# A change to a kernel

A Trainium2 kernel in raw Bass. Each change is traced through the code before it is run; then its result is given, and at the end why.

## The inputs

From the reference program:

~~~python
D_MODEL = 1024
BATCH = 1
SEQ = 512
DEPTH = 2
CHUNK = 64
N_EVEN = (DEPTH + 1) // 2
N_ODD = DEPTH // 2
EPS = 1e-6
POOL_WIDTH = D_MODEL // 2
POOL_WINDOWS = (2, 4, 8, 16)
POOL_N_GROUPS = len(POOL_WINDOWS)
POOL_GROUP = POOL_WIDTH // POOL_N_GROUPS
ATT_HEAD_DIM = 64
ATT_HEADS = (D_MODEL // 2) // ATT_HEAD_DIM
ATT_WIDTH = ATT_HEADS * ATT_HEAD_DIM
ATT_PREV_CHUNKS = 8
REL_CLIP = 256
MIX_IN = POOL_WIDTH + 3 * ATT_WIDTH
MIX_OUT = POOL_WIDTH + ATT_WIDTH
SSM_EXPAND = 2
SSM_D_INNER = SSM_EXPAND * D_MODEL
SSM_HEAD_DIM = 64
SSM_HEADS = SSM_D_INNER // SSM_HEAD_DIM
SSM_GROUPS = 8
SSM_HEADS_PER_GROUP = SSM_HEADS // SSM_GROUPS
SSM_D_STATE = 128
SSM_D_CONV = 4
SSM_CONV_DIM = SSM_D_INNER + 2 * SSM_GROUPS * SSM_D_STATE
SSM_IN = SSM_D_INNER + SSM_CONV_DIM + SSM_HEADS
DT_MIN = 0.001
DT_MAX = 0.1
MOE_GROUPS = 4
MOE_EXPERTS_PER_GROUP = 8
MOE_EXPERTS = MOE_GROUPS * MOE_EXPERTS_PER_GROUP
MOE_TOP_K = 2
MOE_D_FF = D_MODEL // 8
CTX_LEN = 256
GRID_W = 64
def setup_inputs(seed=0):
    out = dict(first_inputs(seed))
    for name, value in second_inputs(seed + 1).items():
        if name != "x":
            out[name + "_2"] = value
    return out
def setup_inputs(seed=0):
    import zlib
    import numpy as np
    out = dict(_drawn_inputs(seed))
    spreads = {}
    factors = {'rel_bias': 3.024,
     'ssm_conv_b': 3.513,
     'moe_b_group': 4.255,
     'moe_b_expert': 4.02,
     'cf_conv_b_2': 8.0,
     'cf_ln_b_2': 8.0,
     'att_sink_2': 8.0}
    for name, (base, spread) in spreads.items():
        noise = np.random.default_rng([zlib.crc32(name.encode()), seed]).standard_normal(out[name].shape)
        drawn = base * np.exp(spread * noise) if base else spread * noise
        out[name] = jnp.asarray(drawn.astype(out[name].dtype))
    for name, factor in factors.items():
        out[name] = (out[name] * factor).astype(out[name].dtype)
    return out
~~~

## The kernel

This version passes the check below. Parts that the changes do not touch are left out, as marked.

~~~python
from contextlib import ExitStack, contextmanager
import concourse.bass as bass
from concourse import mybir
F32 = mybir.dt.float32
ALU = mybir.AluOpType
ACT = mybir.ActivationFunctionType
AX = mybir.AxisListType.X
P = 128
S = 512
L = 256
D = 1024
KD = D // P
# ... lines 13 to 60 left out
        self.eng, self.key, self.sems, self.old, self.new = eng, key, sems, old, new
# ... lines 62 to 65 left out
    def step(self, name=None):
        return self._bump(self.key, 1, name)
# ... lines 68 to 70 left out
        at = (key, self.loop_name, book[key])
# ... lines 72 to 77 left out
    def _value(self, at, lag=0):
# ... lines 79 to 85 left out
    def at(self, name, lag=0):
        return self._value(self.old[name], lag) if self.old else 1
    def own(self):
        return self._value(self.last)
# ... lines 90 to 105 left out
        self.lane, self.n, self.l, self.parts, self.cut = lane, 0, 0, [], None
# ... lines 107 to 126 left out
        self.cut = self.n
# ... lines 128 to 134 left out
def program(nc, a, out, upto, old, new):
    ctx = ExitStack()
    with ctx:
# ... lines 138 to 144 left out
        xT = sb("xT", [P, KD, S])
        cT = sb("cT", [P, KD, L])
        hT = sb("hT", [P, KD, S + L])
# ... lines 148 to 154 left out
        rstd = scratch[:, 2 * (S + L):3 * (S + L)]
# ... lines 156 to 165 left out
        h_dram = [nc.dram_tensor(f"h_dram_{l}", [S, D], F32).ap() for l in range(2)]
# ... lines 167 to 173 left out
        tensor_done, scalar_done, vector_done, gpsimd_done = (
# ... lines 175 to 178 left out
        rw_landed, rb_landed, small_landed = sems("rw"), sems("rb"), sems("small")
# ... lines 180 to 182 left out
        route_c_landed, h_rows_stored = sems("route_c"), sems("h_rows_stored")
# ... lines 184 to 191 left out
        def V(name, j=0, n=1):
            r = VEC[name] + j
            return vec[:, r:r + n]
# ... lines 195 to 198 left out
        def col(name, j=0, n=1, rows=P):
            o, w = col_at[name]
            assert j + n <= w
            return cols[0:rows, o + j:o + j + n]
# ... lines 203 to 233 left out
        QUAD_MOE = (4, 8)
# ... lines 235 to 238 left out
        def stage_on(n):
            return upto >= n
# ... lines 241 to 262 left out
        h_tok = arena[:, 0:4 * D].rearrange("p (a b) -> p a b", b=D)
# ... lines 264 to 276 left out
        logitT = scan_one
# ... lines 278 to 288 left out
        rw = mE.take(8, 36)
        rb = mE.take(1)
# ... lines 291 to 308 left out
        ctx_kept = part_sum.rearrange("p a n -> p (a n)")
        CTX_FIRST = [("att_k", 0), ("att_v", 0), ("att_q", 0)]
# ... lines 311 to 485 left out
        def jobname(*x):
            return ("job",) + x
# ... lines 488 to 511 left out
        def _(eng):
# ... lines 513 to 516 left out
            def job(*name):
                name = jobname(*name)
                if pe.loop_name is None:
                    if st["kept"] and name[1] == "quad":
                        b = BANKS - 1
                    else:
                        if st["kept"] and st["j"] % BANKS == BANKS - 1:
                            st["j"] += 1
                        b = st["j"] % BANKS
                        st["j"] += 1
                    if b in held:
                        eng.wait_ge(pe.doer(("free",) + held[b]), pe.at(("free",) + held[b]))
                else:
                    l = st["l"]
                    b = (st["j"] + l) % BANKS
                    st["l"] += 1
                    if b in st["in"]:
                        eng.wait_ge(pe.doer(("free",) + st["in"][b]), pe.at(("free",) + st["in"][b]))
                    else:
                        last = old.get(("lastjobs", pe.loop_name), {})
                        if b in last:
                            eng.wait_ge(pe.doer(("free",) + last[b]), pe.at(("free",) + last[b], lag=1))
                    st["in"][b] = name
                held[b] = name
                new[("bank", name)] = b
                return psum[:, b, :], ("full",) + name
# ... lines 543 to 618 left out
            def quad_part(q, kp):
                if kp == 0:
                    quads[q] = job("quad", q)
                    eng.wait_ge(vector_done, pe.at("csilu"))
                b, full = quads[q]
                ws = [take() for _ in range(4)]
                for kk in range(2):
                    k = 2 * kp + kk
                    for j in range(4):
                        w = ws[j][0].rearrange("p k n -> p (k n)")[:, S * kk:S * kk + S]
                        mm = nc.tensor.matmul(b[32 * j:32 * j + 32, :], csilu[:, int(q >= 6), k, :], w,
                                              start=(k == 0), stop=(k == KD - 1), skip_group_check=True)
                mm.then_inc(tensor_done, pe.step([w_[1] for w_ in ws] + ([full] if kp == 3 else [])))
# ... lines 632 to 639 left out
            def norm_sum(name, src_n=KD, c=False, x=True):
                bx = job("ss", name, "x") if x else None
                bc = job("ss", name, "c") if c else None
                if name in SUMMED:
                    eng.wait_ge(vector_done, pe.at(("sq_sum", name)))
                    mm = nc.tensor.matmul(bx[0][:, :], ones[:, :], rstd[:, 0:S], start=True, stop=True)
                    if c:
                        mm.then_inc(tensor_done, pe.step(bx[1]))
                        mm = nc.tensor.matmul(bc[0][:, 0:L], ones[:, :], rstd[:, S:S + L], start=True, stop=True)
                    mm.then_inc(tensor_done, pe.step(bc[1] if c else bx[1]))
                    return
                for k in range(src_n):
                    eng.wait_ge(scalar_done, pe.at(("sq", name, k)))
                    if x:
                        mm = nc.tensor.matmul(bx[0][:, :], ones[:, :], square[:, k % 2, 0:S],
                                              start=(k == 0), stop=(k == src_n - 1))
                        if k == src_n - 1 and c:
                            mm.then_inc(tensor_done, pe.step(bx[1]))
                    if c:
                        mm = nc.tensor.matmul(bc[0][:, 0:L], ones[:, :], square[:, k % 2, S:S + L],
                                              start=(k == 0), stop=(k == src_n - 1))
                    last = [("sq_used", name, k)]
                    if k == src_n - 1:
                        last.append(bc[1] if c else bx[1])
                    mm.then_inc(tensor_done, pe.step(last))
# ... lines 665 to 670 left out
            for k in range(KD):
                b, full = job("xT", k)
# ... lines 673 to 677 left out
            def ctx_column(n, c, w, k0, k1, used=None):
                if k0 == 0:
                    ctx_jobs[n, c] = job(n, 0, c, "c")
                b, full = ctx_jobs[n, c]
                for k in range(k0, k1):
# ... lines 683 to 712 stand in the diff
                            eng.wait_ge(ctx_w_landed, 48)
# ... lines 714 to 736 stand in the diff
                b, full = job("pairs", l)
                eng.wait_ge(vector_done, pe.at(("in_lane", l)))
                eng.wait_ge(vector_done, pe.at(("in_block", l)))
# ... lines 740 to 746 stand in the diff
                    mm = nc.tensor.matmul(b[:, 0:STEPS], in_lane[:, q, :], in_weight[:, q, :], start=(q == 0), stop=(q == 7))
                mm.then_inc(tensor_done, pe.step(full))
                def rows_T(i):
                    eng.wait_ge(rows_landed[i % DEEP], pe.at(("rows", l, i)))
                    for half in range(2):
                        b, full = job("rowsT", l, i, half)
                        for j in range(4):
                            k = 4 * half + j
# ... lines 755 to 852 left out
                sums, st_ = pair_sum_tile(g, n), "A" if g == "A" else "ssm"
# ... lines 854 to 909 left out
            def scoresA(h):
                po, c = 64 * (h % 2), h // 2
# ... lines 912 to 924 left out
            for h in range(8):
# ... lines 926 to 938 left out
                po = 64 * (h % 2)
                for t in range(4):
                    mm = nc.tensor.matmul(b[po:po + 64, t * P:S], vTok[:, t, 64 * h:64 * h + 64],
# ... lines 942 to 948 left out
            for c in range(8):
                if c % 2 == 0:
                    quad_part(3, c // 2)
# ... lines 952 to 960 stand in the diff
                b, full = job("dt")
                for k in range(KD):
                    eng.wait_ge(vector_done, pe.at(("h", "n1_1", k)))
                    mm = nc.tensor.matmul(b[0:32, :], w[0][:, k, 0:32], hT[:, k, 0:S], start=(k == 0), stop=(k == 7))
                mm.then_inc(tensor_done, pe.step([full, w[1]]))
                quad_part(6, 0)
                for n in SSM_IN[0:2]:
                    linear(("ssm", 0, n), lambda k: hT[:, k, :])
# ... lines 969 to 1026 left out
                def out_part(c, k0, k1):
                    if c not in outs:
                        outs[c] = (*job("outM", c, "x"), [take(), take()])
                    b, full, ws = outs[c]
                    for k in range(k0, k1):
                        if k0 == 14 or c >= 3:
                            eng.wait_ge(vector_done, pe.at(("yn", 15)))
                        elif c == 0 and k % 2 == 0:
                            eng.wait_ge(vector_done, pe.at(("yn", k + 1)))
                        mm = nc.tensor.matmul(b, ws[k // 8][0][:, k % 8, :], yT[:, k, :], start=(k == 0), stop=(k == 15))
                    if k1 == 16:
                        mm.then_inc(tensor_done, pe.step([full, ws[0][1], ws[1][1]]))
                out_part(0, 0, 14)
                ssm_y(7, 0)
                out_part(1, 0, 14)
                ssm_y(7, 1)
                out_part(2, 0, 7)
                norm_sum(("g", 7), src_n=2)
                out_part(2, 7, 14)
                for c in range(3):
                    out_part(c, 14, 16)
                for c in range(3, 8):
                    if c == 4:
                        b, full = job("ss", ("b2", 0), "c")
                        for k in range(KD):
# ... lines 1052 to 1064 stand in the diff
                for l in range(2 if upto > 6 else 1):
                    cx = l == 0
                    h_ = lambda k: hT[:, k, :]
                    if l:
                        norm_sum(("b2", l), c=True)
# ... lines 1070 to 1255 left out
        def _(eng):
# ... lines 1257 to 1268 left out
            def quad_put(q, kp):
                for kind, l, b in QUADS[q]:
                    put(a[kind][l][2 * P * kp:2 * P * (kp + 1), S * b:S * (b + 1)].rearrange("(k p) n -> p k n", p=P),
                        dst=lambda s: s.rearrange("p k n -> p (k n)").rearrange("p (k n) -> p k n", k=2))
# ... lines 1273 to 1288 left out
                            eng.wait_ge(tensor_done, sp.at(("full",) + (jobname("ssm", 7, "z1", "x") if l else jobname("cT", KD - 1))))
                    elif e == 2:
                        eng.wait_ge(tensor_done, sp.at(("full",) + jobname("out" + "AM"[l], 0, "x")))
                    elif e == 4:
                        eng.wait_ge(tensor_done, sp.at(("full",) + jobname("quad", QUAD_MOE[l])))
                    elif e == 5:
                        eng.wait_ge(tensor_done, sp.at(("full",) + jobname("h_tok", l, 3, 1)))
# ... lines 1296 to 1330 left out
            if stage_on(2):
                moe(0)
            if stage_on(3):
                w = a["ssm_w_in"][0]
                put(block8(w, 6144, 32), dst=lambda s: s[:, :, 0:32])
                for g in range(8):
                    for n in SSM_IN:
                        if g == 0 and n in QUAD_SSM:
                            quad_put(6, QUAD_SSM[n])
                        put(block8(w, ssm_col(g, n)))
                        if g and n in ("C", "x1", "z1") and (g, "Cxz".index(n[0])) in QUAD_PAIR:
                            quad_put(*QUAD_PAIR[g, "Cxz".index(n[0])])
# ... lines 1343 to 1350 stand in the diff
                    for k2 in range(2):
                        put(a["ssm_w_out"][0][1024 * k2:1024 * (k2 + 1), c * P:(c + 1) * P]
                            .rearrange("(k p) n -> p k n", p=P))
            if stage_on(4):
                moe(1)
            if stage_on(6):
# ... lines 1357 to 1378 left out
        def _(eng):
            ac = Count(eng, "scalar_done", sems, old, new)
            def act(out_, in_, f, bias=0.0, scale=1.0, **kw):
                if bias == 0.0 and f != ACT.Copy:
                    bias = col("zero", rows=out_.shape[0]) if out_.start_partition() == 0 else bias0(out_)
                return nc.scalar.activation(out_, in_, f, bias=bias, scale=scale, **kw)
# ... lines 1385 to 1390 left out
            def evac(job_, out_, n=S, rows=None, name=None):
                j = jobname(*job_)
                eng.wait_ge(ac.doer(("full",) + j), ac.at(("full",) + j))
                b = bank(j)
                src = b[:, 0:n] if rows is None else b[rows[0]:rows[1], 0:n]
                copy(out_, src).then_inc(scalar_done, ac.step([("free",) + j] + ([name] if name else [])))
            def tanh_half(job_, out_, n=S, name=None):
                j = jobname(*job_)
                eng.wait_ge(tensor_done, ac.at(("full",) + j))
                act(out_, bank(j)[:, 0:n], ACT.Tanh, scale=0.5).then_inc(scalar_done, ac.step(name))
            def squares(name, src, wait, n=KD, ctxs=None, first=0):
                for k in range(first, first + n):
                    wait(k)
                    prev = sq_state["hist"]
                    if len(prev) >= 2:
                        eng.wait_ge(ac.doer(("sq_used",) + prev[-2]), ac.at(("sq_used",) + prev[-2]))
                    if n == 1 and prev:
                        eng.wait_ge(ac.doer(("sq_used",) + prev[-1]), ac.at(("sq_used",) + prev[-1]))
                    prev.append((name, k))
                    if ctxs is not None:
                        act(square[:, k % 2, S:S + L], ctxs(k), ACT.Square).then_inc(scalar_done, ac.step())
                    act(square[:, k % 2, 0:S], src(k), ACT.Square).then_inc(scalar_done, ac.step(("sq", name, k)))
# ... lines 1413 to 1426 left out
                    eng.wait_ge(tensor_done, ac.at(("full",) + j))
# ... lines 1428 to 1456 left out
            def quad_out(q):
                if q:
                    eng.wait_ge(tensor_done, ac.at(("full",) + jobname("turn", QUAD_ORDER[QUAD_ORDER.index(q) - 1])))
                evac(("quad", q), quad_rows, name=("quad_rows", q))
# ... lines 1461 to 1495 left out
                eng.wait_ge(tensor_done, ac.at(("full",) + j))
# ... lines 1497 to 1507 left out
            for h in range(8):
                for t in range(4):
                    j = jobname("ptA", h, t)
                    eng.wait_ge(tensor_done, ac.at(("full",) + j))
                    if h >= 1:
                        eng.wait_ge(tensor_done, ac.at(("full",) + jobname("oA", h - 1)))
# ... lines 1514 to 1517 left out
                po = 64 * (h % 2)
                evac(("oA", h), aT[po:po + 64, 4 + h // 2, :], rows=(po, po + 64), name=("oA_c", h))
            if stage_on(2):
                router_load(0)
# ... lines 1522 to 1534 stand in the diff
                if l:
                    for i, (n, c) in enumerate(CTX_FIRST):
                        evac((n, 0, c, "c"), ctx_kept[:, L * i:L * i + L], n=L, name=("ctx_kept", i))
                    eng.wait_ge(scalar_done, ac.own())
                    eng.dma_start(ctx_dram, ctx_kept).then_inc(ctx_stored, 16)
                def rows_copy(i):
                    for half in range(2):
                        j = jobname("rowsT", l, i, half)
                        eng.wait_ge(tensor_done, ac.at(("full",) + j))
                        copy(rowsT[:, i % 2, 4 * half:4 * half + 4, :].rearrange("p k n -> p (k n)"), bank(j)).then_inc(scalar_done, ac.step([("free",) + j, ("rowsT", l, i)]))
# ... lines 1545 to 1562 left out
            if stage_on(3):
# ... lines 1564 to 1606 left out
                for g in range(8):
                    for t in range(3):
                        j = jobname("cb", g, t)
                        eng.wait_ge(tensor_done, ac.at(("full",) + j))
# ... lines 1611 to 1635 left out
                    squares(("g", g), lambda k: yT[:, 2 * g + k, :], lambda k: eng.wait_ge(vector_done, ac.at(("yz", g, k))), n=2)
# ... lines 1637 to 1640 left out
            if stage_on(4):
                eng.wait_ge(vector_done, ac.at(("yn", 15)))
                router_load(1)
                for k in range(KD):
                    act(hT[:, k, S:S + L], cT[:, k, :], ACT.Square).then_inc(scalar_done, ac.step(("sq_ctx", k)))
                log_table()
                j = jobname("ss", ("b2", 0), "c")
                eng.wait_ge(tensor_done, ac.at(("full",) + j))
# ... lines 1649 to 1655 stand in the diff
                squares("fin1", lambda k: xT[:, k, :], lambda k: eng.wait_ge(vector_done, ac.at(("x", "moe1", k))))
                log_table()
                eng.wait_ge(vector_done, ac.at(("rstd_used", ac_prev["r"])))
                ac_prev["r"] = ("b2", 0)
                j = jobname("ss", ("b2", 0), "x")
                eng.wait_ge(tensor_done, ac.at(("full",) + j))
                act(rstd[:, 0:S], bank(j), ACT.Ln, bias=col("eps2"), scale=1.0 / D).then_inc(scalar_done, ac.step(("free",) + j))
                j = jobname("ss", "fin1", "x")
                eng.wait_ge(tensor_done, ac.at(("full",) + j))
                act(square[:, 1, 0:S], bank(j), ACT.Ln, bias=col("eps"), scale=1.0 / D).then_inc(scalar_done, ac.step(("free",) + j))
                eng.wait_ge(scalar_done, ac.own())
                act(rstd[:, 0:S], rstd[:, 0:S], ACT.Exp, scale=-0.5).then_inc(scalar_done, ac.step(("rstd", ("b2", 0), "x")))
                act(square[:, 1, 0:S], square[:, 1, 0:S], ACT.Exp, scale=-0.5).then_inc(scalar_done, ac.step("fin1_root"))
            if stage_on(6):
# ... lines 1670 to 1707 left out
                    eng.wait_ge(tensor_done, ac.at(("full",) + j))
                    copy(halved(dst, 0, nb), flat(bank(j), nb)).then_inc(scalar_done, ac.step([("free",) + j, name + ("0",)]))
                for l in range(2 if upto > 6 else 1):
# ... lines 1711 to 1720 left out
                            eng.wait_ge(tensor_done, ac.at(("full",) + j))
# ... lines 1722 to 1751 left out
                            eng.wait_ge(tensor_done, ac.at(("full",) + j))
# ... lines 1753 to 1757 left out
                        eng.wait_ge(tensor_done, ac.at(("full",) + jn))
# ... lines 1759 to 1768 left out
                            eng.wait_ge(tensor_done, ac.at(("full",) + jobname("av", l, rounds[r - 2][0])))
# ... lines 1770 to 1773 left out
                            eng.wait_ge(tensor_done, ac.at(("full",) + jn))
# ... lines 1775 to 1788 left out
                    def ret_decay(h):
# ... lines 1790 to 1795 left out
                        for b_ in range(2):
                            act(rctx[:, b_, :], to_end, ACT.Exp, scale=col("lg", lf),
                                bias=col("lgm", lf) if b_ else col("zero")).then_inc(scalar_done, ac.step())
                            act(rtmp[:, b_, :], to_start, ACT.Exp, scale=col("lg", lb),
                                bias=col("lgp", lb) if b_ else col("zero")).then_inc(scalar_done, ac.step(("rtmp", l, h)))
# ... lines 1801 to 1886 left out
        def _(eng):
            ve = Count(eng, "vector_done", sems, old, new)
            v = nc.vector
            def ts(out_, in0, s1, s2=None, op0=ALU.mult, op1=None):
                if op1 is None:
                    return v.tensor_scalar(out_, in0, s1, None, op0)
                return v.tensor_scalar(out_, in0, s1, s2, op0, op1)
            def tt(out_, in0, in1, op):
                return v.tensor_tensor(out_, in0, in1, op)
            def stt(out_, in0, s, in1, op0=ALU.mult, op1=ALU.mult):
                return v.scalar_tensor_tensor(out_, in0, s, in1, op0, op1)
            def red(out_, in_, op, negate=False):
                return v.tensor_reduce(out_, in_, AX, op, negate=negate)
            def full(*name):
                j = jobname(*name)
                eng.wait_ge(ve.doer(("full",) + j), ve.at(("full",) + j))
                return bank(j), ("free",) + j
# ... lines 1904 to 1955 left out
            def quad_add(q):
                b, free = full("turn", q)
                back = lambda x: x.rearrange("p (j r) -> p r j", r=4)
                if q < 6:
                    tt(back(col("mod", 16 * q, 16)), b[:, 0:16].rearrange("p (r j) -> p r j", j=4),
                       back(V("ada_b", 16 * q, 16)), ALU.add).then_inc(vector_done, ve.step([free, ("quad", q)]))
                    return
                bv = b[:, 0:32].rearrange("p (r v j) -> p r v j", v=2, j=4)
                for vv in range(2):
                    for j0, j1, l, bb in quad_runs(q):
                        n = 4 * (j1 - j0)
                        tt(back(col("mod2", 48 * l + 24 * vv + 4 * bb, n)), bv[:, :, vv, j0:j1],
                           back(V("b_mod_2", 24 * l + 4 * bb, n)), ALU.add).then_inc(vector_done, ve.step([free, ("quad", q)]))
            def modulated(name, w, scale, shift, src, ctx_part=None):
                eng.wait_ge(vector_done, ve.own())
                stt(col("A", 0, 8), scale, 1.0, w, ALU.add, ALU.mult).then_inc(vector_done, ve.step())
                if ctx_part:
                    stt(col("A2", 0, 8), ctx_part[0], 1.0, w, ALU.add, ALU.mult).then_inc(vector_done, ve.step())
                eng.wait_ge(vector_done, ve.own())
                eng.wait_ge(scalar_done, ve.at(("rstd", name, "x")))
                for k in range(KD + 1):
                    if k < KD:
                        stt(hT[:, k, 0:S], src(k), col("A", k), rstd[:, 0:S]).then_inc(vector_done, ve.step([("hs", name, k)] + ([] if ctx_part else [("rstd_used", name)])))
                    if k >= 1:
                        eng.wait_ge(vector_done, ve.at(("hs", name, k - 1)))
                        ts(hT[:, k - 1, 0:S], hT[:, k - 1, 0:S], shift(k - 1), op0=ALU.add).then_inc(vector_done, ve.step(("h", name, k - 1)))
                if ctx_part:
                    modulated_ctx(name, ctx_part[1])
# ... lines 1984 to 2006 left out
            eng.wait_ge(tensor_done, ve.at(("full",) + jobname("xT", KD - 1)))
            v.memset(up[:, :, 0:16], 0.0).then_inc(vector_done, ve.step("up_zero"))
            quad_add(0)
            M = lambda l, part, k, n=1: col("mod", 48 * l + 8 * part + k, n)
            modulated("n1_0", V("norm1_w", 0, 8), M(0, 1, 0, 8), lambda k: M(0, 0, k), lambda k: xT[:, k, :])
            eng.wait_ge(const_landed, ve.at("const"))
            half = lambda k0, h: hT[:, k0:k0 + 4, S // 2 * h:S // 2 * h + S // 2]
# ... lines 2014 to 2040 left out
            eng.wait_ge(tensor_done, ve.at(("full",) + jobname("inA", 1, "x")))
# ... lines 2042 to 2084 left out
                        eng.wait_ge(tensor_done, ve.at(("full",) + jobname("ptA", h - 2, t)))
# ... lines 2086 to 2089 left out
            def nrA(h):
# ... lines 2091 to 2094 left out
                for t in range(4):
                    pr = prob[h % 2][t][:, 0:P * (t + 1)]
                    ts(pr, pr, col("stat", 32 + t)).then_inc(vector_done, ve.step(("probA", h, t)))
# ... lines 2098 to 2104 left out
            def sum_square(name, k):
                if k < 1:
                    return
                w = S + L if SUMMED[name] else S
                eng.wait_ge(scalar_done, ve.at(("sq", name, k)))
                eng.wait_ge(vector_done, ve.own())
                if k == 1:
# ... lines 2112 to 2130 stand in the diff
                G, E = rt[:, :, 0:4], rt[:, :, 4:36]
                m = rs_[:, 0, :]
# ... lines 2133 to 2137 left out
                ts(r1[:, :, 4:8], r1[:, :, 0:4], 0.0, op0=ALU.is_equal).then_inc(vector_done, ve.step())
# ... lines 2139 to 2249 left out
            def moe(l):
# ... lines 2251 to 2280 left out
                for q in range(5):
# ... lines 2282 to 2285 left out
                    if q:
                        for k in (2 * q - 2, 2 * q - 1):
# ... lines 2288 to 2294 stand in the diff
                b, free = full("dt")
                eng.wait_ge(dtb_landed, ve.at("dtb"))
                ts(dtT[0:32, 0, :], b[0:32, :], col("dtb", rows=32), op0=ALU.add).then_inc(vector_done, ve.step([free, "dt_v"]))
# ... lines 2298 to 2302 left out
                ts(dtT[0:32, 1, :], dtT[0:32, 0, :], col("negA", rows=32), -1.0, ALU.mult, ALU.mult).then_inc(vector_done, ve.step())
# ... lines 2304 to 2312 left out
                            eng.wait_ge(tensor_done, ve.at(("full",) + jobname("cb", g - 1, 3)))
# ... lines 2314 to 2403 left out
                        eng.wait_ge(tensor_done, ve.at(("full",) + jobname("ssm", 0, "z1", "x")))
# ... lines 2405 to 2458 left out
                for c in range(8):
                    b, free = full("outM", c, "x")
                    stt(xT[:, c, :], b, M(1, 2, c), xT[:, c, :], ALU.mult, ALU.add).then_inc(vector_done, ve.step([free, ("xM", c)]))
# ... lines 2462 to 2474 stand in the diff
                stt(col("A", 0, 8), M2(1, 0, 8), 1.0, V("norm_w_2", 0, 8), ALU.add, ALU.mult).then_inc(vector_done, ve.step())
                eng.wait_ge(vector_done, ve.own())
                tt(col("A", 0, 8), col("A", 0, 8), V("final_norm_w", 0, 8), ALU.mult).then_inc(vector_done, ve.step())
# ... lines 2478 to 2480 left out
                eng.wait_ge(scalar_done, ve.at(("rstd", name, "x")))
                for k in range(KD + 1):
                    if k < KD:
                        stt(hT[:, k, 0:S], xT[:, k, :], col("A", k), rstd[:, 0:S]).then_inc(vector_done, ve.step([("hs", name, k), ("rstd_used", name)]))
                    if k >= 1:
                        eng.wait_ge(vector_done, ve.at(("hs", name, k - 1)))
                        ts(hT[:, k - 1, 0:S], hT[:, k - 1, 0:S], M2(0, k - 1), op0=ALU.add).then_inc(vector_done, ve.step(("h", name, k - 1)))
                eng.wait_ge(scalar_done, ve.at("fin1_root"))
                for k in range(KD):
                    stt(xT[:, k, :], xT[:, k, :], V("final_norm_w", k), square[:, 1, 0:S]).then_inc(vector_done, ve.step(("x_new", 0, k)))
            if stage_on(6):
# ... lines 2492 to 2515 left out
                for l in range(2 if upto > 6 else 1):
# ... lines 2517 to 2576 left out
                            eng.wait_ge(tensor_done, ve.at(("full",) + jobname("pt2", l, *rounds[r - 3], 4)))
# ... lines 2578 to 2634 left out
                            eng.wait_ge(tensor_done, ve.at(("full",) + jobname("pt2", l, n, j, 4)))
# ... lines 2636 to 2639 left out
                    eng.wait_ge(tensor_done, ve.at(("full",) + jobname("att_z", l, *z_parts(l, len(rounds) - 2)[0])))
# ... lines 2641 to 2643 left out
                    eng.wait_ge(tensor_done, ve.at(("full",) + jobname("av", l, rounds[-1][0])))
# ... lines 2645 to 2816 left out
                    norm = ("b2", 1) if l == 0 else "fin2"
# ... lines 2818 to 2850 left out
        def _(eng):
            po = Count(eng, "gpsimd_done", sems, old, new)
            g_ = nc.gpsimd
            def moe(l):
                token_limit, pair_limit, row_limit = eng.to_reg(S - 1), eng.to_reg(2 * S - 1), eng.to_reg(EXPERTS * P - 1)
                def fetch(i):
# ... lines 2857 to 2859 left out
                    eng.indirect_dma_start(rows[:, q, :], None, h_dram[l],
                                           bass.IndirectOffsetOnAxis(ap=pair_u[:, 0, s:s + 1], axis=0), bounds_check=token_limit,
                                           oob_is_err=False).then_inc(rows_landed[q], po.landing(f"rows_{q}", ("rows", l, i)))
                def spare(j):
                    if j >= 2:
                        eng.wait_ge(tensor_done, po.at(("step_done", l, STATIC + j - 2)))
                    elif j:
                        eng.wait_ge(tensor_done, po.at(("full",) + jobname("h_tok", l, 3, 1)))
                        eng.wait_ge(vector_done, po.at(("w_slot", l)))
                        if l == 0:
                            g_.memset(spare_tiles[2], 0.0).then_inc(gpsimd_done, po.step())
                            g_.memset(spare_tiles[3], 0.0).then_inc(gpsimd_done, po.step("spare_clear"))
                            eng.wait_ge(gpsimd_done, po.at("spare_clear"))
                    else:
                        eng.wait_ge(tensor_done, po.at(("full",) + jobname("quad", QUAD_MOE[l])))
                    for h in range(2):
                        q = 2 * (j % 2) + h
                        eng.indirect_dma_start(spare_tiles[q], None, a[f"moe_w_{l}"].rearrange("e p n -> (e p) n"),
# ... lines 2878 to 2884 stand in the diff
                eng.wait_ge(vector_done, po.at(("spare_u", l)))
                spare(0)
# ... lines 2887 to 2889 left out
                for i in range(STEPS):
# ... lines 2891 to 2893 left out
                    eng.wait_ge(vector_done, po.at(("y_rows", l, i)))
                    eng.indirect_dma_start(y_dram[l], bass.IndirectOffsetOnAxis(ap=pair_u[:, 1, s:s + 1], axis=0),
                                           y_rows[:, q, :], None, bounds_check=pair_limit,
                                           oob_is_err=False).then_inc(y_stored[q], po.landing(f"y_stored_{q}", ("y_out", l, i)))
# ... lines 2898 to 3011 left out
~~~

## The check

Each version is built for the chip and then run in the instruction-level simulator with its race detector on. The run must end, and the outputs must be finite and agree with the reference within bounds. A version can fail by a data race, a semaphore race, a deadlock, NaN or inf, wrong values, a read of memory that it has not written, or a refusal by the build. The simulator fills memory that was never written with NaN and refuses most reads of bytes that still belong to an earlier tile.

## Change 1, to the kernel above

~~~diff
--- before.py
+++ after.py
@@ -683,30 +683,42 @@
                     mm = nc.tensor.matmul(b[:, 0:L], w[:, k, :], hT[:, k, S:S + L], start=(k == 0), stop=(k == KD - 1))
                 if k1 == KD:
                     mm.then_inc(tensor_done, pe.step([full] + ([used] if used else [])))
+            routes = {}
+            def route_part(l, k0, k1):
+                if k0 == 0:
+                    eng.wait_ge(rw_landed, pe.at(("rw", l)))
+                    b, full = job("route_shift", l)
+                    eng.wait_ge(vector_done, pe.at(("quad", (1, 4)[l])))
+                    for k in range(KD):
+                        mm = nc.tensor.matmul(b[0:36, 0:1], rw[:, k, :], col("mod", 48 * l + 24 + k), start=(k == 0), stop=(k == KD - 1))
+                    mm.then_inc(tensor_done, pe.step(full))
+                    routes[l] = job("route", l)
+                b, full = routes[l]
+                for k in range(k0, k1):
+                    eng.wait_ge(vector_done, pe.at(("scaled", l, k)))
+                    mm = nc.tensor.matmul(b[0:36, :], rw[:, k, :], hT[:, k, 0:S], start=(k == 0), stop=(k == KD - 1))
+                if k1 == KD:
+                    mm.then_inc(tensor_done, pe.step(full))
             def moe(l):
+                route_part(l, KD - 2, KD - 1)
+                quad_part(QUAD_MOE[l], 0)
+                norm_sum(f"n2_{l}")
+                route_part(l, KD - 1, KD)
                 quad_part(QUAD_MOE[l], 1)
-                eng.wait_ge(rw_landed, pe.at(("rw", l)))
-                b, full = job("route", l)
-                for k in range(KD):
-                    eng.wait_ge(vector_done, pe.at(("h", f"n2_{l}", k)))
-                    mm = nc.tensor.matmul(b[0:36, :], rw[:, k, :], hT[:, k, 0:S], start=(k == 0), stop=(k == KD - 1))
-                mm.then_inc(tensor_done, pe.step(full))
-                def token_rows(t):
-                    for half in range(2):
+                def token_rows(half, *some):
+                    for t in some:
                         b, full = job("h_tok", l, t, half)
                         for j in range(4):
+                            eng.wait_ge(scalar_done, pe.at(("h", f"n2_{l}", 4 * half + j)))
                             mm = nc.tensor.transpose(b[:, j * P:(j + 1) * P], hT[:, 4 * half + j, t * P:(t + 1) * P], C("ident"))
                         mm.then_inc(tensor_done, pe.step(full))
-                token_rows(0)
-                quad_part(QUAD_MOE[l], 2)
-                quad_part(QUAD_MOE[l], 3)
                 b, full = job("logits", l)
                 eng.wait_ge(vector_done, pe.at(("biased", l)))
                 for t in range(4):
                     mm = nc.tensor.transpose(b[:, 36 * t:36 * t + 36], logitT[0:36, t * P:(t + 1) * P], C("ident")[0:36, 0:36])
                 mm.then_inc(tensor_done, pe.step(full))
-                for t in range(1, 4):
-                    token_rows(t)
+                quad_part(QUAD_MOE[l], 2)
+                quad_part(QUAD_MOE[l], 3)
                 def first_ctx(i, k0, k1):
                     if l:
                         if k0 == 0:
@@ -714,23 +726,26 @@
                             eng.wait_ge(vector_done, pe.at(("hc", ("b2", 0), KD - 1)))
                         ctx_column(*CTX_FIRST[i], ctx_w[:, i], k0, k1)
                 first_ctx(0, 0, KD)
+                if l == 0:
+                    token_rows(0, 0)
                 b, full = job("picksT", l)
                 eng.wait_ge(vector_done, pe.at(("picks", l)))
                 for t in range(4):
                     mm = nc.tensor.transpose(b[0:32, t * P:(t + 1) * P], r4[:, t, 0:32], C("ident"))
                 mm.then_inc(tensor_done, pe.step(full))
-                first_ctx(1, 0, 4)
+                token_rows(0, *range(1 - l, 4))
                 b, full = job("ends", l)
                 eng.wait_ge(vector_done, pe.at(("need", l)))
                 nc.tensor.matmul(b[0:32, 0:1], R("prefix", 32), e_col[0:32, 1:2], start=True, stop=True).then_inc(tensor_done, pe.step(full))
-                first_ctx(1, 4, KD)
+                token_rows(1, 0, 1)
                 b, full = job("slots", l)
                 eng.wait_ge(vector_done, pe.at(("slot_of", l)))
                 for t in range(4):
                     mm = nc.tensor.transpose(b[:, 32 * t:32 * t + 32], slot_of[0:32, t * P:(t + 1) * P], C("ident")[0:32, 0:32])
                 mm.then_inc(tensor_done, pe.step(full))
+                token_rows(1, 2, 3)
                 quad_turn(QUAD_MOE[l])
-                first_ctx(2, 0, 4)
+                first_ctx(1, 0, KD)
                 b, full = job("experts", l)
                 eng.wait_ge(vector_done, pe.at(("ended", l)))
                 nc.tensor.matmul(b[:, 0:2 * SPARE], ones[0:32, :], spare_t[0:32, 0, :], start=True, stop=True).then_inc(tensor_done, pe.step(full))
@@ -740,7 +755,7 @@
                 for q in range(8):
                     mm = nc.tensor.matmul(b[:, 0:STEPS], in_lane[:, q, :], in_block[:, q, :], start=(q == 0), stop=(q == 7))
                 mm.then_inc(tensor_done, pe.step(full))
-                first_ctx(2, 4, KD)
+                first_ctx(2, 0, KD)
                 b, full = job("w_slots", l)
                 eng.wait_ge(vector_done, pe.at(("in_weight", l)))
                 for q in range(8):
@@ -952,9 +967,9 @@
                 linear(("outA", c), lambda k: aT[:, k, :])
                 if c == 6:
                     quad_turn(3)
+                    if stage_on(2):
+                        route_part(0, 0, KD - 2)
             if stage_on(2):
-                quad_part(QUAD_MOE[0], 0)
-                norm_sum("n2_0")
                 moe(0)
             if stage_on(3):
                 w = take()
@@ -1052,13 +1067,15 @@
                             eng.wait_ge(scalar_done, pe.at(("sq_ctx", k)))
                             mm = nc.tensor.matmul(b[:, 0:L], ones[:, :], hT[:, k, S:S + L], start=(k == 0), stop=(k == KD - 1))
                         mm.then_inc(tensor_done, pe.step(full))
-                    if c >= 4:
-                        quad_part(5, c - 4)
-                    out_part(c, 0, 16)
+                    if c < 7:
+                        quad_part(5, c - 3)
+                        out_part(c, 0, 16)
                 quad_turn(5)
+                out_part(7, 0, 8)
+                if stage_on(4):
+                    route_part(1, 0, KD - 2)
+                out_part(7, 8, 16)
             if stage_on(4):
-                quad_part(QUAD_MOE[1], 0)
-                norm_sum("n2_1")
                 moe(1)
             if stage_on(6):
                 eng.wait_ge(small_landed, pe.at("small"))
@@ -1343,8 +1360,8 @@
                 for c in range(8):
                     if c in (4, 6):
                         expert_put(1, c - 4, c - 3)
-                    if c >= 4:
-                        quad_put(5, c - 4)
+                    if 3 <= c < 7:
+                        quad_put(5, c - 3)
                     if c == 7:
                         for i, (n, q) in enumerate(CTX_FIRST):
                             eng.dma_start(ctx_w[:, i], block8(a["w_in_2"][0], COL[n] + P * q)).then_inc(ctx_w_landed, 16)
@@ -1522,13 +1539,17 @@
                 squares("n2_0", lambda k: xT[:, k, :], lambda k: (quad_out(3) if k == 6 else None, eng.wait_ge(vector_done, ac.at(("xA", k)))))
                 inv_root("n2_0", D, col("eps"))
             def moe(l):
-                for t in range(4):
-                    for half in range(2):
+                for half in range(2):
+                    for k in range(4 * half, 4 * half + 4):
+                        eng.wait_ge(gpsimd_done, ac.at(("rooted", l, k)))
+                        act(hT[:, k, 0:S], hT[:, k, 0:S], ACT.Identity, bias=col("mod", 48 * l + 24 + k)).then_inc(scalar_done, ac.step(("h", f"n2_{l}", k)))
+                    if half == 0:
+                        quad_out(QUAD_MOE[l])
+                for half in range(2):
+                    for t in range(4):
                         evac(("h_tok", l, t, half), h_tok[:, t, half * S:(half + 1) * S])
-                    if t == 0:
-                        quad_out(QUAD_MOE[l])
-                    eng.wait_ge(scalar_done, ac.own())
-                    eng.dma_start(h_dram[l][t * P:(t + 1) * P, :], h_tok[:, t, :]).then_inc(h_rows_stored, 16)
+                        eng.wait_ge(scalar_done, ac.own())
+                        eng.dma_start(h_dram[l][t * P:(t + 1) * P, half * S:(half + 1) * S], h_tok[:, t, half * S:(half + 1) * S]).then_inc(h_rows_stored, 16)
                 eng.wait_ge(vector_done, ac.at(("top2", l)))
                 act(r1[:, :, 0:4], r1[:, :, 0:4], ACT.Exp).then_inc(scalar_done, ac.step(("eg", l)))
                 act(rs_[:, 4, :], rs_[:, 4, :], ACT.Exp).then_inc(scalar_done, ac.step(("er", l)))
@@ -1649,7 +1670,7 @@
                 act(rstd[:, S:S + L], bank(j)[:, 0:L], ACT.Ln, bias=col("eps"), scale=1.0 / D).then_inc(scalar_done, ac.step(("free",) + j))
                 eng.wait_ge(scalar_done, ac.own())
                 act(rstd[:, S:S + L], rstd[:, S:S + L], ACT.Exp, scale=-0.5).then_inc(scalar_done, ac.step(("rstd", ("b2", 0), "c")))
-                squares("n2_1", lambda k: xT[:, k, :], lambda k: (quad_out(5) if k == 7 else None, eng.wait_ge(vector_done, ac.at(("xM", k)))))
+                squares("n2_1", lambda k: xT[:, k, :], lambda k: (quad_out(5) if k == 6 else None, eng.wait_ge(vector_done, ac.at(("xM", k)))))
                 inv_root("n2_1", D, col("eps"))
                 moe(1)
             if stage_on(5):
@@ -2112,19 +2133,28 @@
                     tt(rstd[:, 0:w], square[:, 0, 0:w], square[:, 1, 0:w], ALU.add).then_inc(vector_done, ve.step([("sq_used", name, 0), ("sq_used", name, 1)]))
                 else:
                     tt(rstd[:, 0:w], rstd[:, 0:w], square[:, k % 2, 0:w], ALU.add).then_inc(vector_done, ve.step([("sq_used", name, k)] + ([("sq_sum", name)] if k == KD - 1 else [])))
-            def residual(jobs, gate, name, norm):
-                for k in range(8):
-                    b, free = full(*jobs(k))
-                    stt(xT[:, k, :], b, gate(k), xT[:, k, :], ALU.mult, ALU.add).then_inc(vector_done, ve.step([free, (name, k)]))
-                    if k:
-                        sum_square(norm, k - 1)
-                sum_square(norm, KD - 1)
-            residual(lambda k: ("outA", k, "x"), lambda k: M(0, 2, k), "xA", "n2_0")
-            quad_add(3)
+            def scaled(l, k):
+                eng.wait_ge(vector_done, ve.own())
+                ts(hT[:, k, 0:S], xT[:, k, :], col("A", k)).then_inc(vector_done, ve.step(("scaled", l, k)))
+            stt(col("A", 0, 8), M(0, 4, 0, 8), 1.0, V("norm2_w", 0, 8), ALU.add, ALU.mult).then_inc(vector_done, ve.step())
+            for k in range(KD):
+                if k == KD - 1:
+                    quad_add(3)
+                b, free = full("outA", k, "x")
+                stt(xT[:, k, :], b, M(0, 2, k), xT[:, k, :], ALU.mult, ALU.add).then_inc(vector_done, ve.step([free, ("xA", k)]))
+                if k:
+                    sum_square("n2_0", k - 1)
+                scaled(0, k)
+            sum_square("n2_0", KD - 1)
             def route(l):
+                eng.wait_ge(rb_landed, ve.at(("rb", l)))
+                b, free = full("route_shift", l)
+                tt(rb[0:36, :], rb[0:36, :], b[0:36, 0:1], ALU.add).then_inc(vector_done, ve.step(free))
                 b, free = full("route", l)
-                eng.wait_ge(rb_landed, ve.at(("rb", l)))
-                ts(logitT[0:36, :], b[0:36, :], rb[0:36, :], op0=ALU.add).then_inc(vector_done, ve.step([free, ("biased", l)]))
+                eng.wait_ge(scalar_done, ve.at(("rstd", f"n2_{l}", "x")))
+                tt(logitT[0:36, :], b[0:36, :], rstd[0:36, 0:S], ALU.mult).then_inc(vector_done, ve.step([free, ("rstd_used", f"n2_{l}")]))
+                eng.wait_ge(vector_done, ve.own())
+                ts(logitT[0:36, :], logitT[0:36, :], rb[0:36, :], op0=ALU.add).then_inc(vector_done, ve.step(("biased", l)))
                 b, free = full("logits", l)
                 v.tensor_copy(rt[:, :, :], b[:, 0:144].rearrange("p (t n) -> p t n", t=4)).then_inc(vector_done, ve.step(free))
                 eng.wait_ge(vector_done, ve.own())
@@ -2288,7 +2318,6 @@
                             b, free = full("moe_y", l, k)
                             stt(xT[:, k, :], b, M(l, 5, k), xT[:, k, :], ALU.mult, ALU.add).then_inc(vector_done, ve.step([free, ("x", loop, k)]))
             if stage_on(2):
-                modulated("n2_0", V("norm2_w", 0, 8), M(0, 4, 0, 8), lambda k: M(0, 3, k), lambda k: xT[:, k, :])
                 moe(0)
             if stage_on(3):
                 modulated("n1_1", V("norm1_w", 8, 8), M(1, 1, 0, 8), lambda k: M(1, 0, k), lambda k: xT[:, k, :])
@@ -2462,13 +2491,19 @@
                     if c:
                         sum_square("n2_1", c - 1)
                     if c == 6:
+                        quad_add(5)
+                        eng.wait_ge(vector_done, ve.own())
+                        stt(col("A", 0, 8), M(1, 4, 0, 8), 1.0, V("norm2_w", 8, 8), ALU.add, ALU.mult).then_inc(vector_done, ve.step())
+                        for k in range(KD - 1):
+                            scaled(1, k)
+                    if c == 7:
+                        scaled(1, 7)
+                    if c == 5:
                         stt(col("A2", 0, 8), col("mod2", 32, 8), 1.0, V("norm_w_2", 0, 8), ALU.add, ALU.mult).then_inc(vector_done, ve.step())
                         eng.wait_ge(vector_done, ve.own())
                         modulated_ctx(("b2", 0), lambda k: col("mod2", 24 + k))
                 sum_square("n2_1", KD - 1)
-                quad_add(5)
             if stage_on(4):
-                modulated("n2_1", V("norm2_w", 8, 8), M(1, 4, 0, 8), lambda k: M(1, 3, k), lambda k: xT[:, k, :])
                 M2 = lambda part, k, n=1, vv=0: col("mod2", 24 * vv + 8 * part + k, n)
                 moe(1)
             if stage_on(5):
@@ -2878,7 +2913,11 @@
                                                bass.IndirectOffsetOnAxis(ap=spare_u[:, 2 * j + h:2 * j + h + 1], axis=0),
                                                bounds_check=row_limit,
                                                oob_is_err=False).then_inc(spare_landed[q], po.landing(f"spare_{q}", ("spare", l, j, h)))
-                eng.wait_ge(h_rows_stored, 64 * (l + 1))
+                eng.wait_ge(tensor_done, po.at(("full",) + jobname("route", l)))
+                eng.wait_ge(scalar_done, po.at(("rstd", f"n2_{l}", "x")))
+                for k in range(KD):
+                    g_.tensor_tensor(hT[:, k, 0:S], hT[:, k, 0:S], rstd[:, 0:S], ALU.mult).then_inc(gpsimd_done, po.step(("rooted", l, k)))
+                eng.wait_ge(h_rows_stored, 128 * (l + 1))
                 eng.wait_ge(vector_done, po.at(("token_u", l)))
                 for i in range(DEEP):
                     fetch(i)
~~~

### Trace

1. Hunks in order.
- PE `moe`: new `route_part` (jobs `route_shift` and `route`, reads `rw`, `hT`, `col("mod")`). `token_rows` becomes half-major and is spread between picksT, ends and slots. `first_ctx` calls move.
- PE outA loop: `route_part(0, 0, 6)` at c == 6.
- PE outM loop: quad 5 runs one trip earlier, and `route_part(1, 0, 6)` is inside outM 7.
- SP: `quad_put(5, c - 3)` for c 3 to 6.
- ACT `moe`: adds the shift to `hT`, evacuates `h_tok` by halves, issues eight half-row DMAs; `quad_out(5)` moves to k == 6.
- Vector: `scaled`, new order of `quad_add(3)` and `quad_add(5)`, `route` uses `rstd` and `rb`, two `modulated` calls removed.
- Pool: multiplies `hT` by `rstd`, then waits 128 * (l + 1).

2. Weight stream order. PE for c = 3 takes four tiles in `quad_part(5, 0)`, then two in `out_part(3, ...)`. SP at c = 3 puts `quad_put(5, 0)` and then two `ssm_w_out` tiles. At c = 6 both use part 3, and c = 7 has only two tiles on both sides. The orders agree. In `moe` the quad parts still go 0, 1, 2, 3.

3. Is `col("mod", 48 * l + 24 + k)` written before PE reads it? Columns 24 to 31 lie in quad 1 (16 to 31), and columns 72 to 79 in quad 4 (64 to 79). The wait `("quad", (1, 4)[l])` names exactly these. For the scale, M(1, 4) is columns 80 to 87, quad 5; `quad_add(5)` and `eng.wait_ge(vector_done, ve.own())` come just before its read. That closes.

4. Does the layer 0 outA stretch lock? PE `quad_turn(3)` needs ACT's `quad_out(3)` at k == 6, after square 5, which needs xA 5. Vector reaches xA 5 from outA 5, already issued. Then `route_part(0, 0, 6)` waits `scaled(0, 5)`, which Vector issues at k = 5, before `quad_add(3)` at k = 7. No cycle. At layer 1, Vector at c = 6 waits turn 5; ACT needs square 5 and quad 5, whose last part precedes `out_part(6, ...)`. PE then issues turn 5, and `scaled(1, 5)` follows. No cycle there either.

5. `hT` in three stages. Vector writes the scaled values, PE reads them into `route`, Pool waits `("full",) + jobname("route", l)` and the rstd step, ACT waits `("rooted", l, k)`, and PE transposes wait `("h", ...)` on scalar_done. Every pass has its wait. Pool's operands are SBUF, and the ACT bias is [128, 1]. For `h_rows_stored`, eight DMAs of 16 make 128 per layer, matching `128 * (l + 1)`. Who overlays `rstd` during routing is in lines left out.

6. `rb` is increased in place after `rb_landed`, and `router_load(1)` reloads it. The final `ts` on `logitT` follows an `own()` wait. Fine.

7. PSUM banks in `moe(0)`. `route_shift` and `route` are freed at the start of `route(l)`. From `route_shift` at +0: route +1, outA 7 +2, quad 4 +3, ss +4, logits +5, h_tok(0,0) +6, picksT +7. With all eight banks rotating here, h_tok(1,0) at +8 reuses `route_shift`, freed by Vector long before logits. Fine.

8. Does picksT at layer 0 depend on ACT's exps, which now stand behind all h_tok evacuations? PE issues h_tok(1,0) only after picksT. Whether `("picks", l)` waits on `("eg", l)` is in lines left out (2139 to 2249), so that stays open.

9. PSUM banks in `moe(1)`, where `first_ctx` is live. After logits PE issues `first_ctx(0, 0, KD)`, whose `job(n, 0, c, "c")` takes a bank: call it +0. Then picksT +1; `token_rows(0, *range(1 - l, 4))` is range(0, 4), so h_tok half 0 of t = 0, 1, 2, 3 take +2 to +5; ends +6; `token_rows(1, 0, 1)` takes +7 for h_tok(0,1) and +8 for h_tok(1,1). The Trainium skill gives PSUM eight banks per partition, so the ring is seven with one kept, or eight without. With seven, h_tok(0,1) at +7 lands on the bank of the first ctx job; with eight, h_tok(1,1) at +8 does.
There `job` runs `eng.wait_ge(pe.doer(("free",) + held[b]), ...)`, with held[b] the ctx job.

10. Who frees that ctx job? ACT does: `evac((n, 0, c, "c"), ctx_kept[...])` under `if l:`. In ACT's program that line stands after the whole loop `for half in range(2): for t in range(4): evac(("h_tok", l, t, half), ...)` and after both Exp lines. Each evac waits its job's full. So ACT cannot reach the ctx evac until h_tok(3,1) is full, while PE cannot issue h_tok(0,1) (or h_tok(1,1) on an eight-bank ring) until the ctx evac has run. Both are in-order streams, so this is a cycle.

11. Was the cycle there before? In the old order every h_tok job of layer 1 preceded `first_ctx(0, 0, KD)`. ACT could finish all h_tok evacuations and reach the ctx evacs. The move of the half-1 transposes, and of most half-0 ones, behind the ctx job creates the cycle. At layer 0 `first_ctx` does nothing, so only `moe(1)` locks. No printed line frees the bank elsewhere; the only printed evac for CTX_FIRST is that one.

12. Weighing. The data path, counts, stream order and new operands close on the printed lines. The bank cycle in `moe(1)` does not depend on timing: PE waits for ACT to free the ctx bank, and ACT waits for PE to fill a later h_tok job. It holds for either ring size. The possible picks/exps cycle of step 8 would end the same way. The forecast is a hang in the second expert layer.

Verdict before the run: it deadlocks (chance of passing: 5 in 100).

### Result

The version deadlocked.

~~~text
DeadlockException: Deadlock detected!
simulate(): machine quiescent with 18 timeline(s) still parked — deadlock:
  core 0 I-12427: parked on SemWait { wait: SyncWait { sync_type: semaphore, id: 100, ant_name: Some("tensor_done"), wait_mode: sem_ge_imm, wait_value: Some(651), wait_reg: None }, receive_overhead_ns: 0 }
  core 0 I-14447: parked on SemWait { wait: SyncWait { sync_type: semaphore, id: 100, ant_name: Some("tensor_done"), wait_mode: sem_ge_imm, wait_value: Some(648), wait_reg: None }, receive_overhead_ns: 8 }
  core 0 I-19495: parked on SemWait { wait: SyncWait { sync_type: semaphore, id: 100, ant_name: Some("tensor_done"), wait_mode: sem_ge_imm, wait_value: Some(649), wait_reg: None }, receive_overhead_ns: 7 }
[cut]
~~~

## Trying a fix

Steps 9 to 11 found it. The waits fit an eight-bank ring, counting `tensor_done` from the first ctx job at 640: ACT likely waits 648, h_tok(1,1); Vector 649, slots; SP 651, h_tok(3,1). ACT must free the ctx bank before half 1.

~~~diff
--- before.py
+++ after.py
@@ -1551,9 +1551,12 @@
                         eng.wait_ge(scalar_done, ac.own())
                         eng.dma_start(h_dram[l][t * P:(t + 1) * P, half * S:(half + 1) * S], h_tok[:, t, half * S:(half + 1) * S]).then_inc(h_rows_stored, 16)
+                    if l and half == 0:
+                        n, c = CTX_FIRST[0]
+                        evac((n, 0, c, "c"), ctx_kept[:, 0:L], n=L, name=("ctx_kept", 0))
                 eng.wait_ge(vector_done, ac.at(("top2", l)))
                 act(r1[:, :, 0:4], r1[:, :, 0:4], ACT.Exp).then_inc(scalar_done, ac.step(("eg", l)))
                 act(rs_[:, 4, :], rs_[:, 4, :], ACT.Exp).then_inc(scalar_done, ac.step(("er", l)))
                 if l:
-                    for i, (n, c) in enumerate(CTX_FIRST):
+                    for i, (n, c) in enumerate(CTX_FIRST[1:], 1):
                         evac((n, 0, c, "c"), ctx_kept[:, L * i:L * i + L], n=L, name=("ctx_kept", i))
                     eng.wait_ge(scalar_done, ac.own())
~~~

PE fills the first ctx job before all half-0 h_tok jobs, so ACT can evacuate it after them and free the bank for half 1. Those jobs follow picksT, which likely keeps the write of `ctx_kept` behind `top2`. The other two ctx jobs follow the last h_tok job. The number of steps is unchanged. The risk is an overlay of `ctx_kept`, or a later fault that the hang hid. Chance of passing: 82 in 100.

The patched version passed the check.

The run ends and the outputs agree, which bears out the bank cycle; the patched version was not run on a chip. The patch cures the fault and keeps PE's new order. At layer 1, ACT's half-1 copies now stand behind one ctx copy. "ACT must free the ctx bank before half 1" is too strict: on eight banks the copy could also follow h_tok(0,1). That `top2` orders the write rests on left-out lines.

## Why change 1 failed

The rule comes from the code's `wait_ge` lines: `job` may reuse a bank only once its holder's `("free",)` step is reached, and each engine takes its own waits in program order. Before the change every layer-1 `h_tok` job came ahead of the first ctx job, so ACT's late ctx evacuation was harmless. A chip would hang too (not run): the Trainium skill's hang-debugging page lists unsatisfiable semaphore waits as a cause.

The trace in hindsight. The forecast was right, for the true cause. Steps 9 and 10 decided it: the bank count from the ctx job and ACT's program order. Step 9 left the ring at seven or eight; the message fits eight, so h_tok(1,1) is likely the blocked job.

Step 11 is false in "most half-0 ones": at layer 1 `range(1 - l, 4)` is range(0, 4), so all four moved behind the ctx job.

Step 8's doubt rested on left-out lines. The patched version keeps both Exp lines behind all `h_tok` evacuations and h_tok(1,0) behind picksT at layer 0, and it ends, so no such cycle exists. Step 5 left open who overlays `rstd`, also on left-out lines; the passing run shows no fault there.

To carry over. When jobs move past another job in a rotating PSUM bank ring, count forward to the job that reuses its bank, and check that the engine freeing that bank does not first wait, in its own program order, for that job or a later one, directly or through another engine.
